# A change to a kernel

A Trainium2 kernel in raw Bass. Each change is traced through the code before it is run; then its result is given, and at the end why.

## The inputs

From the reference program:

~~~python
D_MODEL = 1024
BATCH = 1
SEQ = 256
DEPTH = 2
GRID_W = 64
CTX_LEN = 256
D_MIX = 1024
HEAD_DIM = 64
EPS = 1e-6
A_GROUPS = 4
A_WIDTH = A_GROUPS * HEAD_DIM
CHUNK = 128
B_HEADS = 8
B_KV_HEADS = 2
B_GROUP = B_HEADS // B_KV_HEADS
B_WIDTH = B_HEADS * HEAD_DIM
B_KV_WIDTH = B_KV_HEADS * HEAD_DIM
Q_BLOCK = 128
ATTN_SCALE = HEAD_DIM ** -0.5
ROPE_THETA = 10000.0
HALF_ROT = HEAD_DIM // 2
ROPE_FREQS = HALF_ROT // 2
C_HEADS = 4
C_WIDTH = C_HEADS * HEAD_DIM
M_CHUNK = 128
F_BIAS_LO = 3.0
F_BIAS_HI = 6.0
SPLIT_SIZES = (A_WIDTH, A_WIDTH, A_WIDTH,
               B_WIDTH, B_KV_WIDTH, B_KV_WIDTH, B_WIDTH,
               C_WIDTH, C_WIDTH, C_WIDTH, C_WIDTH, C_WIDTH, 4 * C_HEADS)
D_IN = 3 * A_WIDTH + 2 * B_WIDTH + 2 * B_KV_WIDTH + 5 * C_WIDTH + 4 * C_HEADS
N_MIXERS = 2
N_A_LAYERS = (DEPTH + 1) // 2
N_B_LAYERS = DEPTH // 2
ATTN_SCALE_2 = HEAD_DIM ** -0.5
A_DILATED = ((128, 1), (512, 4), (2048, 16))
A_N_GROUPS = 3
B_HEADS_2 = D_MODEL // HEAD_DIM
def setup_inputs(seed=0):
    out = dict(first_inputs(seed))
    for name, value in second_inputs(seed + 1).items():
        if name != "x":
            out[name + "_2"] = value
    return out
def setup_inputs(seed=0):
    import zlib
    import numpy as np
    out = dict(_drawn_inputs(seed))
    spreads = {}
    factors = {'b_ada': 4.506,
     'g_norm': 5.502,
     'b_s': 8.0,
     'g_q': 8.0,
     'g_k': 8.0,
     'g_head': 8.0,
     'norm_mix_2': 8.0,
     'norm_ffn_2': 4.813,
     'rel_bias_2': 4.696,
     'a_q_norm_2': 8.0,
     'a_k_norm_2': 8.0,
     'b_f_bias_2': 8.0,
     'b_q_norm_2': 8.0,
     'b_k_norm_2': 8.0,
     'router_group_b_2': 7.751,
     'router_expert_b_2': 8.0}
    for name, (base, spread) in spreads.items():
        noise = np.random.default_rng([zlib.crc32(name.encode()), seed]).standard_normal(out[name].shape)
        drawn = base * np.exp(spread * noise) if base else spread * noise
        out[name] = __import__('jax').numpy.asarray(drawn.astype(out[name].dtype))
    for name, factor in factors.items():
        out[name] = (out[name] * factor).astype(out[name].dtype)
    return out
~~~

## The kernel

This version passes the check below. Parts that the changes do not touch are left out, as marked.

~~~python
from contextlib import ExitStack
import numpy as np
import concourse.bass as bass
from concourse import mybir
F32 = mybir.dt.float32
F32R = mybir.dt.float32r
ALU = mybir.AluOpType
ACT = mybir.ActivationFunctionType
AX = mybir.AxisListType
D = 1024
KB = D // 128
T = 4
LAT = (2, 3)
# ... lines 14 to 19 left out
D_IN = 3344
AU, AV, AZ, BQ, BK, BV, BZ, CQ, CK, CV, CO, CZ, CG = 0, 256, 512, 768, 1280, 1408, 1536, 2048, 2304, 2560, 2816, 3072, 3328
RING = 6
SLOT = 2048
GELU = 0.7978845608028654
N_EXP = 16
CONV = 3
FF = 256
PLACES = ((0,), (0, 1), (1,), (1,))
EXPERTS = [(s, e) for e in range(4) for s in (1, 0, 2, 3)]
MOE_UNITS = [(x, t) for x, (s, _) in enumerate(EXPERTS) for t in PLACES[s]]
MOE_ITEMS = [(0, 0), (0, 1)] + [it for x in range(1, N_EXP) for it in ((x, 0), (x, 1), (x - 1, 2))] + [(N_EXP - 1, 2)]
# ... lines 32 to 46 left out
def max_steps(group):
    t0, blocks, _ = group
# ... lines 49 to 94 left out
def build(nc, A, out):
    es = ExitStack()
    with es:
        def sb(name, cols, rows=128):
# ... lines 99 to 101 left out
        X = sb("X", T * D).rearrange("p (t d) -> p t d", t=T)
        xt_at = nc.sbuf_base
        assert xt_at == ring_at + 4 * (RING * SLOT + T * D)
        XT = sb("XT", KB * 512).rearrange("p (k n) -> p k n", k=KB)
        p_at = nc.sbuf_base
        Pf = sb("P", T * D_IN)
        P = Pf.rearrange("p (t d) -> p t d", t=T)
# ... lines 109 to 116 left out
        def split(name, cols, at):
            return nc.alloc_sbuf_tensor_at(name, [128, cols], F32R, offset=at)[:, :]
        WP = split("WP", CONV * 2 * SLOT, p_at).rearrange("p (c s n) -> p c s n", c=CONV, s=2)
        XP = split("XP", 2 * KB * 256, q_at).rearrange("p (s k n) -> p s k n", s=2, k=KB)
        HP = split("HP", 2 * 1024, acc_at).rearrange("p (s n) -> p s n", s=2)
        gr_at = nc.sbuf_base
        GRf = sb("GR", 2 * D)
        GR = GRf.rearrange("p (s d) -> p s d", s=2)
# ... lines 125 to 127 left out
        K = sb("K", NK)
# ... lines 129 to 132 left out
        M2 = sb("M2", 96).rearrange("p (l j) -> p l j", l=2)
        A1 = sb("A1", 32).rearrange("p (l s j) -> p l s j", l=2, s=2)
        A2 = sb("A2", 32).rearrange("p (l s j) -> p l s j", l=2, s=2)
# ... lines 136 to 140 left out
        RB = sb("RB", 40).rearrange("p (l d) -> p l d", l=2)
        RWf = sb("RW", 2 * KB * 20 + 16)
        RW = RWf[:, 0:2 * KB * 20].rearrange("p (l k d) -> p l k d", l=2, k=KB)
# ... lines 144 to 155 left out
        WB = [split(f"WB_{i}", 2048, at).rearrange("p (c s n) -> p c s n", c=2, s=2)
# ... lines 157 to 164 left out
        def bank(b, lo=0, hi=512):
            return ps[:, b * 512 + lo:b * 512 + hi]
        ident = K[:, K_ID:K_ID + 128]
        ones = K[:, K_ONE:K_ONE + 128]
        tri = [K[:, K_U:K_U + 128], K[:, K_L:K_L + 128]]
        mask = [K[:, K_MU:K_MU + 128], K[:, K_ML:K_ML + 128]]
        eps = K[:, K_EPS:K_EPS + 1]
# ... lines 172 to 176 left out
        ss, rstd = sm(4), sm(4)
# ... lines 178 to 188 left out
        warm = sm(1)
# ... lines 190 to 193 left out
        def S(name):
            if name not in sem:
                sem[name] = es.enter_context(nc.semaphore(name))
            return sem[name]
# ... lines 198 to 200 left out
        items = ring_items()
        for name in ("const_in", "rows_in", "rows_late", "x_in", "oh_in", "chain_dve", "chain_act", "pe_freed", "dve_freed",
# ... lines 203 to 209 stand in the diff
                     "groups", "perm_T", "perm_T_sb", "px", "px_act", "px_dve", "lf_abs", "lf_ln", "lf", "cums", "cums_sb", "x_tile", "gained", "moe_y", "yg", "y_rows", "logits_T", "logits_sb",
                     "args_exp", "vw", "kv", "states", "qk", "z", "z_T", "z_T_sb", "from_state", "inter", "num", "num_used"):
# ... lines 212 to 215 left out
            def up(self, name, k=1):
                self.n[name] = self.n.get(name, 0) + k
                return self.n[name]
# ... lines 219 to 226 left out
        def slot(n):
            return ring[:, (n % RING) * SLOT:(n % RING + 1) * SLOT]
        def item_ready(eng, n):
            eng.wait_ge(full[n % RING], 16 * fills[n])
# ... lines 231 to 249 left out
        for n, it in enumerate(flat):
# ... lines 251 to 259 left out
            first = len(it) < 5 or it[4] == 0
# ... lines 261 to 281 left out
                released.append(("outp", outs + tiles - 1 if it[2] == 0 else outs))
# ... lines 283 to 301 left out
        def conv_used(i, m):
            x, part = MOE_ITEMS[m]
            if part == 1:
                return "moe_gu", unit_moe(i, x, PLACES[EXPERTS[x][0]][-1])
            return "w_used", 31 * i + sum(p != 1 for _, p in MOE_ITEMS[:m + 1])
        GI = Pf[:, 13092:13096].bitcast(mybir.dt.int32)
        PM = GR[:, 1, 512:1024].rearrange("p (n t j) -> p n t j", n=2, t=2)
        PMT = GR[:, 1, 0:512].rearrange("p (n t j) -> p n t j", n=2, t=2)
        YG = XT[:, 0:4, :].rearrange("p (n a) d -> p n (a d)", n=2)
        block = es.enter_context(nc.Block())
        @block.sync
        def _(sp):
# ... lines 314 to 342 left out
            while n < len(flat):
# ... lines 344 to 353 left out
                _, layer, x, part = flat[n]
# ... lines 355 to 372 left out
            for t in LAT:
                sp.wait_ge(S("x_tile"), X_MOE[1] - 3 + t)
                sp.dma_start(out[0, (t - 2) * 128:(t - 1) * 128, :], X[:, t, :]).then_inc(S("out_done"), 16)
# ... lines 376 to 382 left out
        O = X[:, 0:2, :].rearrange("p t (k n) -> p (t k) n", n=256)
        NCUM = split("NCUM", 384, q_at + 4 * 4608)
        CUM = Qf[:, 4992:5024].rearrange("p (t h) -> p t h", t=2)
        R = Pf[:, 12288:13056]
        GT = Pf[:, 13056:13088]
# ... lines 388 to 393 stand in the diff
        def released_block(q):
            ch, k = q // 8, q % 8
            return ("b_used", 7 * ch + k + 1) if k < 7 else ("proj", mixer_units(ch))
        def mixer_units(ch):
            first = "awin" if ch < 18 else "bwin"
# ... lines 399 to 404 left out
        rounded = split("rounded", 400, p_at + 4 * 12672)
        def win_block(q):
# ... lines 407 to 409 left out
            cols = slice((k % 4) * w, (k % 4) * w + w)
# ... lines 411 to 435 left out
        def forget_chunks():
            return [(kind, 1024 * a + 512 * h, (FQT[:, 4 * h:4 * h + 4, :], FKT[:, 4 * h:4 * h + 4, :],
                                                 FV[:, :, h, 64:1088].rearrange("p t (h n) -> p t h n", h=8)[:, :, :, 0:64])[a])
                    for a, kind in enumerate("qkv") for h in range(2)]
        def pool_block2(pool):
            def table(part, v, dst, sem_):
                pair, g = v // 3, v % 3
                base = hankel[part, g, 16 * g + 2 * pair:16 * g + 2 * pair + 2, :]
# ... lines 444 to 449 stand in the diff
                table(0, v, HBH[:, v], hk_hi[v])
            for v in range(4):
                table(1, v, HBL[:, v], hk_lo[v])
            for v in range(24):
                pool.wait_ge(S("scores"), UNITS_BLOCK1 + v + 1)
                if v + 6 < 24:
# ... lines 456 to 465 stand in the diff
                act.wait_ge(S("xt_dve"), 4 * n + 2 * half - 2)
                ks = slice(4 * half, 4 * half + 4)
                s_.activation(YP[:, 0, ks], XR[:, ks], ACT.Copy).then_inc(S("y_hi"), 1)
            def high_of(item_kind, chunks, first, n, k):
# ... lines 470 to 478 left out
                s_.activation(block_slot(q)[:, 0], w, ACT.Copy).then_inc(S("b_hi"), 1)
# ... lines 480 to 484 left out
            def qkv(item_kind, chunks, first, gain, beside=None):
                def high(n, k):
                    high_of(item_kind, chunks, first, n, k)
                def transposed(dst, col):
                    for t in range(2):
                        act.wait_ge(S("p2a"), c.up("p2a"))
                        s_.activation(dst[:, :, 128 * t:128 * t + 128],
                                      bank(4 + t).rearrange("p (a n) -> p a n", a=4), ACT.Identity,
                                      scale=G2[:, col:col + 1]).then_inc(S("a2p"), 1)
                def out(kind, dst, t):
                    if kind == "v":
                        evict(dst[:, t, :], lambda b: b)
                    else:
# ... lines 498 to 500 left out
                        s_.activation(Ef[:, 512 * t:512 * t + 512], bank(u % 4), ACT.Square).then_inc(S("evict"), 1)
                act.wait_ge(S("pv"), c.at("units"))
# ... lines 503 to 519 left out
            def dilated_attention(half):
                c.up("row_max", 12)
                for u in range(12):
                    cols = 384 if u % 3 == 0 else 256
                    s_.activation(PB2[:, u % 2, :, 0:cols], exponentials(u, cols), ACT.Exp).then_inc(S("probs"), 1)
                    if half == 0 and u >= 8:
                        high_of("awin", dilated_chunks(1), 9, 0, u - 8)
            def forget_attention():
# ... lines 528 to 531 left out
                for p in range(8):
                    x = exponentials(p, 384)
                    for i in range(2):
                        for b, cols in enumerate((slice(0, 256), slice(256, 384))):
# ... lines 536 to 544 stand in the diff
                        act.wait_ge(S("px"), 8 * i + 8)
                    if m >= CONV:
                        name, value = conv_used(i, m - CONV)
                        act.wait_ge(S(name), value)
                    s_.activation(WP[:, (m + 1) % CONV, 0], slot(first + m), ACT.Copy).then_inc(S("w_hi"), 1)
                def exponential(n):
                    from_dve()
                    s_.activation(R[:, 48:48 + n], R[:, 48:48 + n], ACT.Exp).then_inc(S("a2d"), 1)
                def sorted_tokens(half):
                    for k in range(4 * half, 4 * half + 4, 2):
                        act.wait_ge(S("px"), 8 * i + k + 1)
                        s_.activation(XT[:, k, 0:256], bank(k, 0, 256), ACT.Identity, scale=A2[:, i, 1, k:k + 1],
                                      bias=M2[:, i, 24 + k:25 + k]).then_inc(S("px_act"), 1)
                    act.wait_ge(S("px_act"), 4 * i + 2 * half + 2)
                    act.wait_ge(S("px_dve"), 4 * i + 2 * half + 2)
                    ks = slice(4 * half, 4 * half + 4)
                    s_.activation(XP[:, 0, ks], XT[:, ks, 0:256], ACT.Copy).then_inc(S("x_hi"), 1)
                exponential(8)
# ... lines 563 to 570 stand in the diff
                high(2)
                for x, (s, _) in enumerate(EXPERTS):
                    us = [(2 * (x % 2) + t, unit_moe(i, x, t)) for t in PLACES[s]]
# ... lines 574 to 595 left out
            act.wait_ge(S("pv"), c.at("units"))
# ... lines 597 to 599 left out
            def log_sigmoid():
                act.wait_ge(S("lf_abs"), 1)
                link(s_.activation(BB[:, 0:32], BB[:, 0:32], ACT.Exp, scale=-1.0))
                s_.activation(BB[:, 0:32], BB[:, 0:32], ACT.Ln, bias=ones[:, 0:1]).then_inc(S("lf_ln"), 1)
# ... lines 604 to 607 left out
        def dve_block2(dve, c, invert_rstd, link, to, tt, ts, from_act, from_pe, ada_ops, ada_cols, pending, mods, norm, row_max, split_max, columns_of, out_proj, v):
            def split_x(n, half):
                dve.wait_ge(S("y_hi"), 2 * n + half - 1)
                ks = slice(4 * half, 4 * half + 4)
                tt(YP[:, 1, ks], XR[:, ks], YP[:, 0, ks].bitcast(F32), ALU.subtract).then_inc(S("y_lo"), 1)
            def low_of(item_kind, chunks, first, n, k):
# ... lines 614 to 619 left out
                tt(b[:, 1], w, b[:, 0].bitcast(F32), ALU.subtract).then_inc(S("b_lo"), 1)
# ... lines 621 to 625 left out
            def qkv(item_kind, chunks, first, mod=None, beside={}):
                ops = iter(())
                def low(n, k):
                    low_of(item_kind, chunks, first, n, k)
                    next(ops, None)
# ... lines 631 to 667 left out
            def first_max(mx, hot, x, w):
                link(v.reduce_max(mx, x, AX.X))
                link(tt(hot, x, bc(mx, 4), ALU.is_equal))
# ... lines 671 to 679 stand in the diff
                    tt(b[:, 1], slot(first + m), b[:, 0].bitcast(F32), ALU.subtract).then_inc(S("w_lo"), 1)
                at = [56]
# ... lines 682 to 687 left out
                lg = R[:, 0:40].rearrange("p (t n) -> p t n", t=2)
# ... lines 689 to 697 left out
                c44 = pairs.rearrange("p (g h) -> p g h", g=4)
                pos2 = pos.rearrange("p (n t) -> p n t", n=2)
# ... lines 700 to 707 stand in the diff
                link(v.reduce_max(w, hot, AX.X))
                to("d2p", tt(hot, hot, bc(w, 4), ALU.is_equal))
                to("d2a", tt(p, lg[:, :, 0:4], bc(mx, 4), ALU.subtract))
# ... lines 711 to 727 left out
                link(tt(c44, rows(back, 4), bc(back, 4), ALU.is_gt))
                link(tt(c44, c44, rows(size, 4), ALU.mult))
                link(v.reduce_sum(start, c44, AX.X))
                link(tt(q, bank(3, 4, 12).rearrange("p (t g) -> p t g", t=2), rows(start, 2), ALU.add))
# ... lines 732 to 738 stand in the diff
                link(v.reciprocal(gw, sm_))
                first_max(v1, hot1, e4, w)
                link(v.scalar_tensor_tensor(e4, hot1, NEG, e4, ALU.mult, ALU.add))
                first_max(v2, hot2, e4, w)
                to("d2a", tt(R[:, 48:50], v2, v1, ALU.subtract))
                def sorted_tokens(half):
                    for k in range(4 * half + 1, 4 * half + 4, 2):
                        dve.wait_ge(S("px"), 8 * i + k + 1)
                        v.tensor_scalar(XT[:, k, 0:256], bank(k, 0, 256), A2[:, i, 1, k:k + 1], M2[:, i, 24 + k:25 + k],
                                        ALU.mult, ALU.add).then_inc(S("px_dve"), 1)
                    dve.wait_ge(S("x_hi"), 2 * i + half + 1)
# ... lines 750 to 757 stand in the diff
                from_act()
                link(ts(e1, R[:, 48:50], 1.0, op0=ALU.add))
# ... lines 760 to 772 left out
                def gated(place, n):
                    cols = slice(512 * n, 512 * n + 512)
                    tt(YG[:, place, cols], bank(4 + 2 * place + n), GR[:, 0, cols], ALU.mult).then_inc(S("yg"), 1)
                for x, (s, e) in enumerate(EXPERTS):
# ... lines 777 to 793 left out
                    if x == N_EXP - 2:
                        dve.wait_ge(S("gate_rows_sb"), c.up("gate_rows_sb"))
# ... lines 796 to 809 left out
                    to("x_tile", ins)
# ... lines 811 to 824 left out
            def finals(p, b):
                dve.wait_ge(S("pv"), c.at("pv"))
                link(v.reciprocal(RINV2, b[:, 256:512]))
                to("o_used", tt(O[:, p, :], b[:, 0:256], RINV2, ALU.mult))
            def dilated_attention(half):
# ... lines 830 to 855 left out
                for _ in ops:
                    pass
# ... lines 858 to 863 stand in the diff
                    row_step(p, 8, nm[:, p])
                dve.wait_ge(S("row_log"), c.up("row_log"))
                link(tt(NM2, NM2, RS2, ALU.subtract))
# ... lines 867 to 875 left out
                def out_of(p):
                    dve.wait_ge(S("pv"), c.at("pv"))
                    to("o_used", v.tensor_copy(O[:, p, :], bank(4 + p % 2, 0, 256)))
# ... lines 879 to 886 left out
            norm(LAT, lambda s: A2[:, 0, 0, :], lambda s: M2[:, 0, 0:8], dst=XR)
            entrance("awin", dilated_chunks(0), 0, 1)
            for half in range(2):
# ... lines 890 to 896 stand in the diff
            dve.wait_ge(S("evict"), c.up("evict", 2))
            f = FL.rearrange("p (t h) -> p t h", t=2)
            link(tt(f, f, rows(FB, 2), ALU.add))
# ... lines 900 to 904 left out
            def sums_of_log_sigmoid():
# ... lines 906 to 908 left out
                cums = bank(6, 0, 384)[0:16, :]
                link(v.tensor_copy(NCUM[0:16, :], cums))
# ... lines 911 to 917 stand in the diff
            def passes(dst, x, w, start, stop_):
                for n, (a, b) in enumerate(((0, 0), (0, 1), (1, 0))):
                    ins = mm(dst, x(a), w(b), start=(start and n == 0), stop=(stop_ and n == 2))
                return ins
            def qkv(item_kind, chunks, first, x, mod=False, beside={}):
# ... lines 923 to 927 left out
                for n in range(len(chunks)):
                    us = [c.up("proj") - 1 for _ in range(2)]
                    pe.wait_ge(S("evict"), us[1] - 3)
                    for k in range(8):
# ... lines 932 to 945 left out
                        if k == 5 and before in ("q", "k"):
                            pe.wait_ge(S("o_used"), c.at("o_used"))
# ... lines 948 to 959 left out
                pe.wait_ge(S("a2p"), c.at("a2p"))
            def out_part(kind, g_col):
# ... lines 962 to 968 stand in the diff
                        at = 20 * (KB * i + 4 * r + j)
                        ins = mm(bank(0, 0, 256)[32 * j:32 * j + 32, :], RWf[:, at:at + 32], XT[:, 4 * r + j, 256:512],
                                 start=(r == 0), stop=(r == 1))
# ... lines 972 to 980 left out
                for o, terms in ((bank(3, 0, 4), ((ones, 0), (ones, 1))), (bank(3, 4, 8), ((tri[0], 0),)),
                                 (bank(3, 8, 12), ((ones, 0), (tri[0], 1)))):
                    for n, (a, t) in enumerate(terms):
                        ins = mm(o, a, hot[t], start=(n == 0), stop=(n + 1 == len(terms)))
# ... lines 985 to 996 stand in the diff
                    for t in range(2):
                        ins = tp(bank(2, 256 * n + 128 * t, 256 * n + 128 * t + 128), PM[:, n, t, :])
                ins.then_inc(S("perm_T"), 1)
                def sorted_gates():
                    from_dve()
                    pe.wait_ge(S("px_dve"), 4 * i + 4)
                    for n in range(2):
                        for t in range(2):
                            ins = mm(bank(7, 16 * n, 16 * n + 16), PM[:, n, t, :],
                                     R[:, R_G16 + 16 * t:R_G16 + 16 * t + 16], start=(t == 0), stop=(t == 1))
                    ins.then_inc(S("p2d"), 1)
                def ready(x, part):
# ... lines 1009 to 1014 stand in the diff
                        pe.wait_ge(S("x_lo"), 2 * i + half + 1)
                    for t in PLACES[EXPERTS[x][0]]:
                        for k in range(4):
                            ins = passes(bank(2 * (x % 2) + t),
                                         lambda s: XP[:, s, 4 * half + k, 128 * t:128 * t + 128],
                                         lambda s: w[:, s, k, :],
                                         half == 0 and k == 0, half == 1 and k == 3)
                        if half == 1:
                            ins.then_inc(S("moe_gu"), 1)
                    if half == 0:
                        ins.then_inc(S("w_used"), 1)
                def transposes(x):
                    for t in PLACES[EXPERTS[x][0]]:
                        u = 2 * (x % 2) + t
                        pe.wait_ge(S("moe_hid"), unit_moe(i, x, t))
                        for f in range(2):
                            ins = tp(bank(u, 128 * f, 128 * f + 128), Ef[:, 256 * u + 128 * f:256 * u + 128 * f + 128])
                        ins.then_inc(S("moe_T"), 1)
                def down(x):
                    w = ready(x, 2).rearrange("p s (f n) -> p s f n", f=2)
                    first_, last = {0: 0, 1: 0}, {0: N_EXP - 3, 1: N_EXP - 1}
                    for t in PLACES[EXPERTS[x][0]]:
                        u = 2 * (x % 2) + t
                        pe.wait_ge(S("h_lo"), unit_moe(i, x, t))
                        for n in range(2):
# ... lines 1040 to 1043 left out
                                             x == first_[t] and f == 0, x == last[t] and f == 1)
                            if x == N_EXP - 1:
# ... lines 1046 to 1052 stand in the diff
                    gate_up(x, 0)
                    transposes(x - 1)
                    gate_up(x, 1)
# ... lines 1056 to 1086 left out
            def dilated_attention(half):
                def rows_of(u):
# ... lines 1089 to 1103 left out
                    def bias(b):
# ... lines 1105 to 1110 left out
                def scores_of(u):
# ... lines 1112 to 1115 left out
                    blocks = ((0, 256, 0, 0), (256, 384, 1, 128)) if g == 0 else ((0, 128, 0, 0), (128, 256, 1, 128))
# ... lines 1117 to 1137 left out
                def values_of(u):
                    p, g = u // 3, u % 3
                    pe.wait_ge(S("probs"), probs0 + u + 1)
                    if g == 0 and p >= 2:
                        pe.wait_ge(S("o_used"), used0 + p - 1)
# ... lines 1143 to 1155 left out
                    ins.then_inc(S("pv"), 1)
                probs0 = c.up("probs", 12) - 12
                used0 = c.up("o_used", 4) - 4
                pe.wait_ge(S("rounded"), 2)
# ... lines 1160 to 1171 left out
                for u in range(12):
# ... lines 1173 to 1178 left out
                    if g == 2 and p < 3:
                        if p > 0:
                            pe.wait_ge(S("o_used"), used0 + p)
# ... lines 1182 to 1189 left out
                if half == 1:
                    pe.wait_ge(S("o_used"), used0 + 4)
            def forget_attention():
                def rows_of(p):
                    def bias(b):
# ... lines 1195 to 1201 left out
                def scores_of(p):
                    def bias(b):
# ... lines 1204 to 1207 left out
                def values_of(p):
                    pe.wait_ge(S("probs"), probs0 + p + 1)
                    if p >= 2:
                        pe.wait_ge(S("o_used"), used0 + p - 1)
# ... lines 1212 to 1217 left out
                    ins.then_inc(S("pv"), 1)
                probs0 = c.up("probs", 8) - 8
                used0 = c.up("o_used", 8) - 8
                pe.wait_ge(S("rounded"), 5)
# ... lines 1222 to 1232 left out
                pe.wait_ge(S("o_used"), used0 + 8)
# ... lines 1234 to 1265 left out
        def bc(ap, *shape):
            return ap.unsqueeze(len(ap.shape)).to_broadcast(list(ap.shape) + [shape[0]])
        def rows(ap, n):
            return ap.unsqueeze(1).to_broadcast([ap.shape[0], n] + list(ap.shape[1:]))
        XS = Pf[:, 0:T * D].rearrange("p (t d) -> p t d", t=T)
# ... lines 1271 to 1286 left out
        def _(pool):
# ... lines 1288 to 1291 left out
            nc.gpsimd.tensor_copy(ones_r, ones).then_inc(S("rounded"), 1)
            pool.wait_ge(S("hk_sb"), 1)
            pool.dma_start(hankel.rearrange("a g c j -> c (a g) j"),
                           Qf[0:48, 0:6 * HANKEL].rearrange("c (g j) -> c g j", g=6)).then_inc(S("hk_out"), 16)
            pool.wait_ge(S("hk_out"), 16)
            chained = 1
            def high(q):
                nonlocal chained
                it, w, hi, _ = win_block(q)
                if q % 4 == 0:
                    item_ready(pool, it)
                if q >= 4:
                    name, value = win_block_used(q - 4)
                    pool.wait_ge(S(name), value)
                nc.gpsimd.tensor_copy(hi, w).then_inc(S("chain_pool"), 1)
                chained += 1
            high(0)
            for q in range(56):
# ... lines 1310 to 1313 left out
                nc.gpsimd.tensor_tensor(lo, w, hi.bitcast(F32), ALU.subtract).then_inc(S("win_lo"), 1)
            for l in range(2):
                tiles = slice(0, T) if l == 0 else slice(2, T)
                for half, w in enumerate((CQ, CV)):
                    pool.wait_ge(S("bz_tanh"), 2 * l + half + 1)
                    e, x = P[:, tiles, w:w + 256], P[:, tiles, BZ + 256 * half:BZ + 256 * half + 256]
                    nc.gpsimd.tensor_scalar(e, e, 0.5, 0.5, ALU.mult, ALU.add).then_inc(S("chain_pool"), 1)
# ... lines 1321 to 1331 left out
        def _(act):
            c = Count()
            s_ = nc.scalar
            def link(ins):
                ins.then_inc(S("chain_act"), 1)
                act.wait_ge(S("chain_act"), c.up("chain_act"))
# ... lines 1338 to 1356 left out
            act.dma_start(Pf[0:33, 5000:5000 + 3 * HANKEL], A["bucket_onehot"]).then_inc(S("oh_in"), 16)
# ... lines 1358 to 1362 left out
            s_.activation(silu_c[:, 0:24], VA[:, 0:24], ACT.Tanh, scale=0.5).then_inc(S("silu_e"), 1)
            def roots_ready():
                link(s_.activation(warm, eps, ACT.Sqrt))
            def first_rows():
# ... lines 1367 to 1369 left out
                s_.activation(rstd, ss, ACT.Sqrt, scale=1.0 / D, bias=eps).then_inc(S("a2d"), 1)
# ... lines 1371 to 1374 left out
            def normalized_rows(tiles):
                roots_ready()
                for t in tiles:
                    act.wait_ge(S("x_tile"), c.up("x_tile"))
                    link(s_.activation(XS[:, t, :], X[:, t, :], ACT.Square, accum_out=ss[:, t:t + 1]))
                    s_.activation(rstd[:, t:t + 1], ss[:, t:t + 1], ACT.Sqrt, scale=1.0 / D, bias=eps
                                  ).then_inc(S("a2d"), 1)
# ... lines 1382 to 1384 left out
            def twice_normalized_rows():
                roots_ready()
                for t in LAT:
                    y = XS[:, t - 2, :]
                    act.wait_ge(S("x_tile"), c.up("x_tile"))
                    s_.activation(XS[:, t, :], X[:, t, :], ACT.Square, accum_out=ss[:, t:t + 1]).then_inc(S("a2d"), 1)
# ... lines 1391 to 1399 left out
            def norm(tiles, scale, shift, mods=0, dst=None):
                normalized_rows(tiles)
                if mods:
                    act.wait_ge(S("mods_done"), mods)
                transposed_rows(tiles, scale, shift, dst)
# ... lines 1405 to 1407 left out
            def transposed_block(k, tiles, scale, shift, dst=None):
                act.wait_ge(S("xs_T"), c.up("xs_T", 2) - 1)
                for s in ((0, 1) if len(tiles) == 4 else (0,)):
                    lo, hi = (256, 512) if s == 0 else (0, 256)
                    ins = s_.activation(XT[:, k, lo:hi] if dst is None else dst[:, k, :], bank(k, lo, hi), ACT.Identity,
                                        scale=scale(s)[:, k:k + 1], bias=shift(s)[:, k:k + 1])
                ins.then_inc(S("xt_act"), 1)
            def first_layer_rows(scale, shift):
                def high(k):
                    act.wait_ge(S("xt_act" if k % 2 == 0 else "xt_dve"), k // 2 + 1)
                    s_.activation(XH[:, k], XT[:, k], ACT.Copy).then_inc(S("xt_hi"), 1)
# ... lines 1419 to 1434 left out
            def from_dve():
                act.wait_ge(S("d2a"), c.up("d2a"))
# ... lines 1437 to 1556 left out
        def _(dve):
            c = Count()
            v = nc.vector
            def link(ins):
                ins.then_inc(S("chain_dve"), 1)
                dve.wait_ge(S("chain_dve"), c.up("chain_dve"))
            def to(name, ins):
                ins.then_inc(S(name), 1)
                dve.wait_ge(S(name), c.up(name))
            def tt(out_, a, b, op):
                return v.tensor_tensor(out_, a, b, op)
            def ts(out_, a, s1, s2=None, op0=ALU.mult, op1=ALU.add):
                return v.tensor_scalar(out_, a, s1, s2, op0, op1) if s2 is not None else \
                    v.tensor_scalar(out_, a, s1, None, op0)
# ... lines 1571 to 1652 left out
            def invert_rstd(tiles):
                r_ = rstd[:, tiles[0]:tiles[-1] + 1]
                from_act()
                to("d2a", v.reciprocal(r_, r_))
            def norm(tiles, scale, shift, dst=None):
                for k in range(1, KB, 2):
                    transposed_block(k, tiles, scale, shift, dst)
# ... lines 1660 to 1666 left out
            def first_layer_rows(scale, shift):
                def low(k):
                    dve.wait_ge(S("xt_hi"), k + 1)
                    tt(XL[:, k], XT[:, k], XH[:, k].bitcast(F32), ALU.subtract).then_inc(S("xt_lo"), 1)
# ... lines 1671 to 1821 left out
                    to("o_used", v.tensor_copy(P[:, t0:t0 + 2, BQ + 256 * kv:BQ + 256 * kv + 256],
                                               bank(4).rearrange("p (t n) -> p t n", t=2)))
# ... lines 1824 to 1857 left out
            def out_proj(tiles, side, behind=None):
                dve.wait_ge(S("gate_rows_sb"), c.up("gate_rows_sb", len(set(side(t) for t in tiles))))
                for t in tiles:
                    for n in range(2):
                        u = c.up("outp") - 1
                        dve.wait_ge(S("outp"), u + 1)
                        x = X[:, t, n * 512:n * 512 + 512]
                        to("outp_used", tt(Ef[:, 0:512], bank((u + 2) % 4), GR[:, side(t), n * 512:n * 512 + 512], ALU.mult))
                        ins = tt(x, x, Ef[:, 0:512], ALU.add)
                        if n == 0:
                            link(ins)
                    to("x_tile", ins)
                    (behind or (lambda t: invert_rstd([t])))(t)
# ... lines 1871 to 1916 left out
                to("d2p", v.tensor_copy(Ef[:, 0:512], bank(4)))
# ... lines 1918 to 2067 left out
        def _(pe):
            c = Count()
            mm = nc.tensor.matmul
            def tp(o, i):
                n = i.shape[0]
                return nc.tensor.transpose(o, i, ident[0:n, 0:n])
# ... lines 2074 to 2109 left out
            def norm(tiles, blocks=range(KB)):
                for k in blocks:
                    for t in tiles:
                        if k == 0:
                            pe.wait_ge(S("xs"), c.up("xs"))
                        ins = tp(bank(k, 128 * t, 128 * t + 128), XS[:, t, 128 * k:128 * k + 128])
                    ins.then_inc(S("xs_T"), 1)
                if k == KB - 1:
                    c.up("xt_act", 4)
                    c.up("xt_dve", 4)
                    pe.wait_ge(S("xt_act"), 2)
                    pe.wait_ge(S("xt_dve"), 2)
            def norm_by_tile(tiles):
                complete = c.up("x_tile", len(tiles))
                def transposes(t, blocks):
                    for k in blocks:
                        ins = tp(bank(k, 128 * t, 128 * t + 128), XS[:, t, 128 * k:128 * k + 128])
                        if t == tiles[-1]:
                            ins.then_inc(S("xs_T"), 1)
                for t in tiles[:-1]:
                    pe.wait_ge(S("xs"), c.up("xs"))
                    transposes(t, range(4, KB))
                pe.wait_ge(S("x_tile"), complete)
                for t in tiles[:-1]:
                    transposes(t, range(4))
                pe.wait_ge(S("xs"), c.up("xs"))
                transposes(tiles[-1], range(KB))
                pe.wait_ge(S("xt_act"), c.up("xt_act", 4))
                pe.wait_ge(S("xt_dve"), c.up("xt_dve", 4))
# ... lines 2139 to 2173 left out
            def from_dve(n=1):
                pe.wait_ge(S("d2p"), c.up("d2p", n))
# ... lines 2176 to 2253 left out
            def out_proj(kind, l, tiles, lhs, last_blocks=None):
                pe.wait_ge(S("evict"), c.at("proj"))
                for t in tiles:
                    for n in range(2):
                        its = [index[(kind, l, n * 512, n * 512 + 512, h)] for h in range(2)]
                        u = c.up("outp") - 1
                        if u - outp0[0] >= 4:
                            pe.wait_ge(S("outp_used"), u - 3)
                        b = bank((u + 2) % 4)
                        if last_blocks and u == outp0[0]:
                            project(b, t, its, 0, 512, 512, lhs=lhs, blocks=range(6))
                            last_blocks()
                            pe.wait_ge(S("evict"), c.at("proj"))
                            ins = project(b, t, its, 0, 512, 512, lhs=lhs, blocks=range(6, 8))
                        else:
                            ins = project(b, t, its, 0, 512, 512, lhs=lhs)
                        ins.then_inc(S("outp"), 1)
                outp0[0] = c.at("outp")
# ... lines 2272 to 2482 left out
~~~

## The check

Each version is built for the chip and then run in the instruction-level simulator with its race detector on. The run must end, and the outputs must be finite and agree with the reference within bounds. A version can fail by a data race, a semaphore race, a deadlock, NaN or inf, wrong values, a read of memory that it has not written, or a refusal by the build. The simulator fills memory that was never written with NaN and refuses most reads of bytes that still belong to an earlier tile.

## Change 1, to the kernel above

~~~diff
--- before.py
+++ after.py
@@ -203,7 +203,7 @@
                      "vec_T", "vec_cols", "silu_e", "silu_done", "ada_sums", "ada_cols", "mods_done",
                      "sq_sum", "xs", "xs_T", "xt_act", "xt_dve", "proj", "evict", "a2d", "d2a", "p2d", "d2p",
                      "p2a", "a2p", "row_scores", "row_max", "row_sum", "row_log", "max_rows", "max_T", "shift_rows", "scores", "probs",
-                     "pv", "o_used", "rounded", "gate_rows", "gate_rows_sb", "yT", "yT_act", "yT_dve", "outp", "hk_ps", "hk_sb", "hk_out", "hk_in",
+                     "pv", "o_used", "xs_hi", "xs_lo", "w0_hi", "w0_lo", "rounded", "gate_rows", "gate_rows_sb", "yT", "yT_act", "yT_dve", "outp", "hk_ps", "hk_sb", "hk_out", "hk_in",
                      "moe_gu", "moe_exp", "moe_hid", "moe_T", "moe_hT", "w_hi", "w_lo", "w_used", "h_lo", "x_hi", "x_lo",
                      "out_done", "chain_pool", "gf_in", "rel_in", "moe_dve", "vec_in", "ada_used", "ada_rows_sb", "ada_sums_done", "ada_cols0", "x_in_0", "x_in_1", "x_in_2", "x_in_3",
                      "bz_tanh", "bz_silu", "zm_exp", "b_hi", "b_lo", "b_used", "y_hi", "y_lo", "gains", "xt_hi", "xt_lo", "win_lo", "win_used",
@@ -388,6 +388,11 @@
         HBH = split("HBH", 3072, q_at).rearrange("p (b h s) -> p b h s", b=6, h=2)
         HBL = split("HBL", 2048, q_at + 4 * 3072).rearrange("p (b h s) -> p b h s", b=4, h=2)
         FL = Z
+        XSH = split("XSH", 2048, p_at).rearrange("p (t d) -> p t d", t=2)
+        XSL = split("XSL", 2048, p_at + 4 * 2048).rearrange("p (t d) -> p t d", t=2)
+        XSF = Pf[:, 2048:4096].rearrange("p (t d) -> p t d", t=2)
+        PM_r = WB[0][:, 1, 1].rearrange("p (n t j) -> p n t j", n=2, t=2)
+        C_E = [Pf[:, 13104 + 20 * i:13124 + 20 * i] for i in range(2)]
         XR = Pf[:, 4096:6144].rearrange("p (k n) -> p k n", k=KB)
         def block_slot(q):
             return WB[q % 4 // 2][:, q % 2]
@@ -444,6 +449,10 @@
                 cols = 256 if g == 0 else 128
                 src = bass.AP(tensor=base.tensor, offset=base.offset, ap=[[1, 128], [HANKEL, 2], [1, cols]])
                 pool.dma_start(dst[:, :, 0:cols], src.bitcast(F32R)).then_inc(sem_, 16)
+            def low_rows(i):
+                for t in range(2):
+                    pool.wait_ge(S("xs_hi"), 2 * i + t + 1)
+                    nc.gpsimd.tensor_tensor(XSL[:, t], XSF[:, t], XSH[:, t].bitcast(F32), ALU.subtract).then_inc(S("xs_lo"), 1)
             pool.wait_ge(S("x_tile"), X_BLOCK1)
             nc.gpsimd.tensor_copy(jrev, K[:, K_J:K_J + 128]).then_inc(S("rounded"), 1)
             for v in range(6):
@@ -456,10 +465,12 @@
                     table(0, v + 6, HBH[:, v % 6], hk_hi[v % 6])
                 if v + 4 < 24:
                     table(1, v + 4, HBL[:, v % 4], hk_lo[v % 4])
+            low_rows(0)
             pool.wait_ge(S("x_tile"), X_MOE[0])
             nc.gpsimd.tensor_copy(ident_r, ident).then_inc(S("rounded"), 1)
             nc.gpsimd.tensor_copy(rounded[:, 128:384], K[:, K_MU:K_MU + 256]).then_inc(S("rounded"), 1)
             nc.gpsimd.tensor_copy(both, K[:, K_H:K_H + 16]).then_inc(S("rounded"), 1)
+            low_rows(1)
         def act_block2(act, c, link, norm, transposed_rows, evict, from_dve, rstd_small, exponentials, row_sums, row_logs, gate_rows_out, s_):
             def split_x(n, half):
                 act.wait_ge(S("xt_act"), 4 * n + 2 * half - 2)
@@ -536,9 +547,32 @@
                             ins = s_.activation(PB2[:, p % 2, i, cols], x[:, i, cols], ACT.Exp,
                                                 bias=CUM[:, b, 2 * p + i:2 * p + i + 1])
                     ins.then_inc(S("probs"), 1)
+            def root_of_squares(t):
+                link(s_.activation(XS[:, t, :], X[:, t, :], ACT.Square, accum_out=ss[:, t:t + 1]))
+                s_.activation(rstd[:, t:t + 1], ss[:, t:t + 1], ACT.Sqrt, scale=1.0 / D, bias=eps).then_inc(S("a2d"), 1)
+            def high_rows(t):
+                from_dve()
+                link(s_.activation(XSF[:, t - 2], X[:, t, :], ACT.Identity, scale=rstd[:, t:t + 1]))
+                s_.activation(XSH[:, t - 2], XSF[:, t - 2], ACT.Copy).then_inc(S("xs_hi"), 1)
             def moe(i):
-                norm(LAT, lambda s: A2[:, i, 1, :], lambda s: M2[:, i, 24:32])
+                link(s_.activation(warm, eps, ACT.Sqrt))
+                act.wait_ge(S("x_tile"), c.up("x_tile"))
+                root_of_squares(2)
+                high_rows(2)
+                for k in range(0, KB, 2):
+                    act.wait_ge(S("xs_T"), c.up("xs_T", 2) - 1)
+                    s_.activation(XT[:, k, 256:512], bank(k, 256, 512), ACT.Identity, scale=A2[:, i, 1, k:k + 1]
+                                  ).then_inc(S("xt_act"), 1)
+                act.wait_ge(S("x_tile"), c.up("x_tile"))
+                root_of_squares(3)
+                high_rows(3)
                 first = index[("moe", i, 0, 0)]
+                def first_high():
+                    item_ready(act, first)
+                    for k in range(4):
+                        cols = slice(512 * k, 512 * k + 512)
+                        s_.activation(WP[:, 1, 0, cols], slot(first)[:, cols], ACT.Copy
+                                      ).then_inc(S("w0_hi" if k < 3 else "w_hi"), 1)
                 def high(m):
                     item_ready(act, first + m)
                     if m == 2:
@@ -563,8 +597,8 @@
                 gate_rows_out(1)
                 exponential(2)
                 sorted_tokens(0)
-                high(0)
                 sorted_tokens(1)
+                first_high()
                 act.wait_ge(S("perm_T"), i + 1)
                 s_.activation(GR[:, 1, 0:512], bank(2), ACT.Copy).then_inc(S("perm_T_sb"), 1)
                 high(1)
@@ -671,9 +705,25 @@
                 link(tt(hot, hot, rows(K[:, K_W4:K_W4 + 4], 2), ALU.mult))
                 link(v.reduce_max(w, hot, AX.X))
                 link(tt(hot, hot, bc(w, 4), ALU.is_equal))
+            def shift_logits():
+                for i in range(2):
+                    x = R[:, 56 + 160 * i:216 + 160 * i].rearrange("p (k n) -> p k n", k=KB)
+                    link(tt(x, RW[:, i], bc(M2[:, i, 24:32], 20), ALU.mult))
+                    link(v.reduce_sum(C_E[i], x.rearrange("p k n -> p n k"), AX.X))
             def moe(i):
-                norm(LAT, lambda s: A2[:, i, 1, :], lambda s: M2[:, i, 24:32])
+                for k in range(1, KB, 2):
+                    dve.wait_ge(S("xs_T"), c.up("xs_T", 2))
+                    ts(XT[:, k, 256:512], bank(k, 256, 512), A2[:, i, 1, k:k + 1], op0=ALU.mult).then_inc(S("xt_dve"), 1)
                 first = index[("moe", i, 0, 0)]
+                def first_low():
+                    for k in range(4):
+                        cols = slice(512 * k, 512 * k + 512)
+                        if k < 3:
+                            dve.wait_ge(S("w0_hi"), 3 * i + k + 1)
+                        else:
+                            dve.wait_ge(S("w_hi"), 48 * i + 1)
+                        tt(WP[:, 1, 1, cols], slot(first)[:, cols], WP[:, 1, 0, cols].bitcast(F32), ALU.subtract
+                           ).then_inc(S("w0_lo" if k < 3 else "w_lo"), 1)
                 def low(m):
                     dve.wait_ge(S("w_hi"), 48 * i + m + 1)
                     b = WP[:, (m + 1) % CONV]
@@ -700,8 +750,13 @@
                 W4 = K[:, K_W4:K_W4 + 4]
                 dve.wait_ge(S("logits_T"), i + 1)
                 to("logits_sb", v.tensor_copy(R[:, R_LOGITS:R_LOGITS + 256], bank(0, 0, 256)))
+                link(tt(C_E[i], bank(7, 64, 84), RB[:, i, :], ALU.add))
+                invert_rstd([3])
                 from_pe()
-                link(tt(lg, bank(1, 0, 64).rearrange("p (t n) -> p t n", t=2)[:, :, 0:20], rows(RB[:, i, :], 2), ALU.add))
+                for t in range(2):
+                    ins = v.scalar_tensor_tensor(lg[:, t], bank(1, 32 * t, 32 * t + 20), rstd[:, 2 + t:3 + t], C_E[i],
+                                                 ALU.mult, ALU.add)
+                link(ins)
                 link(v.reduce_max(mx, lg[:, :, 0:4], AX.X))
                 link(tt(hot, lg[:, :, 0:4], bc(mx, 4), ALU.is_equal))
                 link(tt(hot, hot, rows(W4, 2), ALU.mult))
@@ -732,7 +787,7 @@
                 link(tt(q, q, hot, ALU.mult))
                 link(v.reduce_sum(pos2[:, 0, :], q, AX.X))
                 link(ts(pos2[:, 1, :], pos2[:, 0, :], -128.0, op0=ALU.add))
-                to("d2p", tt(GR[:, 1, 512:1024].rearrange("p (m j) -> p m j", m=4), rows(bank(2, 0, 128), 4),
+                to("d2p", tt(WB[0][:, 1, 1].rearrange("p (m j) -> p m j", m=4), rows(bank(2, 0, 128), 4),
                              bc(pos, 128), ALU.is_equal))
                 from_act()
                 link(v.reduce_sum(sm_, p, AX.X))
@@ -750,8 +805,8 @@
                     ks = slice(4 * half, 4 * half + 4)
                     tt(XP[:, 1, ks], XT[:, ks, 0:256], XP[:, 0, ks].bitcast(F32), ALU.subtract).then_inc(S("x_lo"), 1)
                 sorted_tokens(0)
-                low(0)
                 sorted_tokens(1)
+                first_low()
                 link(tt(q, hot, rows(back, 2), ALU.mult))
                 link(v.reduce_sum(place, q, AX.X))
                 link(tt(q, rows(W4, 2), bc(place, 4), ALU.is_equal))
@@ -858,6 +913,9 @@
                 dve.wait_ge(S("ada_cols"), c.at("ada") + 3)
                 for n, ch in enumerate(chunks):
                     columns_of("ada2", 1, ch, bank(6, 8 * n, 8 * n + 8))
+            def first_inverted(t):
+                if t == 2:
+                    invert_rstd([2])
             def forget_attention():
                 nm = NM2.rearrange("p (i q t) -> p q i t", i=2, t=2)
                 for p in range(8):
@@ -890,7 +948,8 @@
                 qkv("awin", dilated_chunks(half), 9 * half, range(6 * half, 6 * half + 3))
                 dilated_attention(half)
             mods("ada2", 1)
-            out_proj(LAT, lambda t: 0)
+            shift_logits()
+            out_proj(LAT, lambda t: 0, first_inverted)
             moe(0)
             norm(LAT, lambda s: A2[:, 1, 0, :], lambda s: M2[:, 1, 0:8], dst=XR)
             entrance("bwin", forget_chunks(), 18, 2)
@@ -911,7 +970,7 @@
                 to("cums_sb", tt(NCUM[32:48, :], cums, NCUM[0:16, :].bitcast(F32), ALU.subtract))
             qkv("bwin", forget_chunks(), 18, beside={0: log_sigmoid, 2: sums_of_log_sigmoid})
             forget_attention()
-            out_proj(LAT, lambda t: 0)
+            out_proj(LAT, lambda t: 0, first_inverted)
             moe(1)
         def pe_block2(pe, c, mm, tp, ada, norm_by_tile, unit, project, from_dve, head, max_rows_transposed, row_bank, gate_rows, out_proj, gate_sets):
             gate_sets[0] = 1
@@ -962,7 +1021,20 @@
                 gate_rows([g_col])
                 out_proj(kind, 0, LAT, lambda kb, t: O[:, kb, 128 * (t - 2):128 * (t - 1)])
             def moe(i):
-                norm_by_tile(LAT)
+                complete = c.up("x_tile", 2)
+                def transposes(t, blocks):
+                    for k in blocks:
+                        ins = tp(bank(k, 128 * t, 128 * t + 128), X[:, t, 128 * k:128 * k + 128])
+                        if t == 3:
+                            ins.then_inc(S("xs_T"), 1)
+                pe.wait_ge(S("x_tile"), complete - 1)
+                transposes(2, range(4, KB))
+                mm(bank(7, 64, 84), ones, C_E[i], start=True, stop=True)
+                pe.wait_ge(S("x_tile"), complete)
+                transposes(2, range(4))
+                transposes(3, range(KB))
+                pe.wait_ge(S("xt_act"), c.up("xt_act", 4))
+                pe.wait_ge(S("xt_dve"), c.up("xt_dve", 4))
                 first = index[("moe", i, 0, 0)]
                 for r in range(2):
                     for j in range(4):
@@ -985,12 +1057,14 @@
                 ins.then_inc(S("p2d"), 1)
                 gate_rows([M2[:, i, 40:48]])
                 from_dve()
+                pe.wait_ge(S("xs_lo"), 2 * i + 2)
                 for k in range(KB):
                     if k == 4:
                         pe.wait_ge(S("gate_rows_sb"), 3 + 2 * i + 2)
                     for t in range(2):
-                        ins = mm(bank(k, 0, 256).rearrange("p (n j) -> p n j", n=2), XS[:, 2 + t, 128 * k:128 * k + 128],
-                                 PM[:, :, t, :], start=(t == 0), stop=(t == 1))
+                        for n, part in enumerate((XSH, XSL)):
+                            ins = mm(bank(k, 0, 256).rearrange("p (n j) -> p n j", n=2), part[:, t, 128 * k:128 * k + 128],
+                                     PM_r[:, :, t, :], start=(t == 0 and n == 0), stop=(t == 1 and n == 1))
                     ins.then_inc(S("px"), 1)
                 pe.wait_ge(S("px_act"), 4 * i + 2)
                 for n in range(2):
@@ -1009,6 +1083,18 @@
                     m = MOE_ITEMS.index((x, part))
                     pe.wait_ge(S("w_lo"), 48 * i + m + 1)
                     return WP[:, (m + 1) % CONV]
+                def first_gate_up():
+                    w = WP[:, 1].rearrange("p s (k n) -> p s k n", k=4)
+                    pe.wait_ge(S("x_lo"), 2 * i + 1)
+                    for k in range(4):
+                        if k < 3:
+                            pe.wait_ge(S("w0_lo"), 3 * i + k + 1)
+                        else:
+                            pe.wait_ge(S("w_lo"), 48 * i + 1)
+                        for t in PLACES[EXPERTS[0][0]]:
+                            ins = passes(bank(t), lambda s: XP[:, s, k, 128 * t:128 * t + 128], lambda s: w[:, s, k, :],
+                                         k == 0, False)
+                    ins.then_inc(S("w_used"), 1)
                 def gate_up(x, half):
                     w = ready(x, half).rearrange("p s (k n) -> p s k n", k=4)
                     if x == 0:
@@ -1046,7 +1132,7 @@
                                 ins.then_inc(S("moe_y"), 1)
                     if x < N_EXP - 1:
                         ins.then_inc(S("w_used"), 1)
-                gate_up(0, 0)
+                first_gate_up()
                 sorted_gates()
                 gate_up(0, 1)
                 for x in range(1, N_EXP):
~~~

### Trace

1. The hunks in order.
- Semaphores xs_hi, xs_lo, w0_hi, w0_lo are added.
- New views: XSH (F32R, P columns 0:2048), XSL (F32R, 2048:4096), XSF (F32 of Pf, 2048:4096), PM_r = WB[0][:, 1, 1], C_E = Pf[13104:13124] and Pf[13124:13144].
- Pool: low_rows writes XSL from XSF and XSH, called once per MoE layer.
- ACT: moe drops norm, adds root_of_squares, high_rows, even-k eviction to XT, first_high in four 512-column pieces in place of high(0).
- DVE: shift_logits, odd-k eviction, first_low in place of low(0), C_E rewritten from bank(7, 64, 84), invert_rstd([3]), logits by scalar_tensor_tensor.
- DVE: the permutation is written to WB[0][:, 1, 1] instead of GR[:, 1, 512:1024].
- DVE: out_proj gets first_inverted.
- PE: transposes of X replace norm_by_tile, a ones matmul of C_E goes into bank 7, the sort matmuls use XSH, XSL and PM_r, and first_gate_up replaces gate_up(0, 0).

2. The move of the permutation. Before the change DVE wrote `GR[:, 1, 512:1024].rearrange("p (m j) -> p m j", m=4)`. These are exactly the bytes of `PM = GR[:, 1, 512:1024]`. After the change the write is `tt(WB[0][:, 1, 1].rearrange(...), rows(bank(2, 0, 128), 4), bc(pos, 128), ALU.is_equal)`, and the definition of PM is unchanged. PM had three readers on PE:
- the sort matmuls, now moved to `PM_r[:, :, t, :]`;
- `tp(bank(2, 256 * n + 128 * t, ...), PM[:, n, t, :])` before perm_T, unchanged;
- `mm(bank(7, 16 * n, 16 * n + 16), PM[:, n, t, :], R[...])` in sorted_gates, unchanged.

Does WB[0][:, 1, 1] alias PM? It is columns 1536:2048 of WB_0, with c=2, s=2, n=512. The addresses `at` are left out at line 157. GR holds 2048 columns from gr_at. If WB_0 were placed at gr_at, columns 1536:2048 would be GR[:, 1, 512:1024] exactly, since 1024 + 512 = 1536.

3. Testing that alias. The kernel records `gr_at = nc.sbuf_base` just before GR, as it records p_at, q_at, acc_at and xt_at, which serve split(). No printed line other than the WB list could use gr_at, although XH and XL are defined out of sight. GR and WB_0 have the same size, 2048 columns. Of the four 512-column blocks of WB_0, the change picks the one whose offset equals that of PM. These facts agree with WB_0 lying at gr_at, so PM_r is the F32R name of PM's bytes. The two remaining readers then get the same ones and zeros, which no rounding alters. The alias is inferred, because the deciding line is left out. Without it, the transposes would read stale bytes.

4. a2d and d2a counts, layer i. ACT: x_tile, Square, Sqrt raises a2d (first). DVE out_proj at t=2 runs `to("x_tile")`, then invert_rstd([2]): from_act, then `to("d2a")`. high_rows(2) consumes that d2a. At t=3, first_inverted does nothing. ACT raises the second a2d after x_tile for t=3, and DVE takes it in invert_rstd([3]). Both sides see two a2d and two d2a before exponential(8), in the same order. The Square writes XS[:, t] = P columns 2048:4096, which is XSF[:, t-2]. It is linked before XSF is written, and XSF is linked before the Copy to XSH.

5. Deadlock test. ACT finishes high_rows(2), then waits on xs_T. xs_T needs PE's `x_tile >= complete`, which DVE raises without ACT. ACT waits xs_T at base+1, 3, 5, 7 for k=0, 2, 4, 6, and DVE waits base+2, 4, 6, 8. PE raises eight, for t=3 and k=0..7. PE waits four xt_act and four xt_dve, computes logits_T, and DVE reaches invert_rstd([3]). By then ACT has raised a2d and waits on d2a. PE's `xs_lo >= 2*i+2` needs xs_hi 2i+2 from high_rows(3), which precedes exponential(8). Pool's low_rows(0) follows the table loop and precedes its wait on X_MOE[0]. No cycle forms. The counters for xs skip this norm on PE and on its producer in the removed norm; part of that producer is left out.

6. PSUM, PE entry. After `x_tile >= complete - 1`, PE transposes into banks 4..7, columns 256:384, while out_proj uses `bank((u + 2) % 4)`, banks 0..3. Banks 0..3 are written after `complete`, which follows DVE's last out_proj read. The earlier readers of banks 4..7 (attention, gate rows) stand before out_proj in DVE's chain. The C_E matmul in bank 7 with start=True clears bits, not data, as the Trainium skill's "PSUM — Partial Sum Buffer" states. The t=2 transpose in columns 256:384 survives, and nothing accumulates onto it. Bank 7's eviction is k=7, on DVE. The read of bank(7, 64, 84) follows logits_T, which PE issues after that matmul. Matmuls complete in program order, per that page. The next PE write to bank 7 (sort k=7) follows `from_dve()`. gate_rows is left out.

7. C_E. shift_logits writes C_E through linked instructions before out_proj, so x_tile orders it before PE's read. DVE's overwrite follows logits_T. Columns 13104:13144 clear GI (13092:13096) and GT, and fit in 13376. `rounded` starts at 12672 and ends at 13072. The scratch for i=1 is R[216:376], P columns 12504:12664, below it. Whether attention keeps live data in that part of R is left out. M2[:, 1] is filled by the time `mods("ada2", 1)` runs, just before. Values: logits = rstd · (X·A2 @ RW) + Σ shift·RW + RB, and the ones matmul sums over partitions. This equals the old form. In the two scalar_tensor_tensor calls only one tensor input is in PSUM. Only the second is linked, they write disjoint halves, and DVE is in-order.

8. XSL in place over XSF. Pool reads XSF and XSH after xs_hi and writes the same elements on the same partitions. PE reads after xs_lo. XSH is WP[:, 0, 0] and XSL is WP[:, 0, 1]. Slot 0 is first written at m=2, behind `act.wait_ge(S("px"), 8 * i + 8)`, and low(2) follows w_hi. That closes the reuse. In layer 1 the next norm rewrites XS after x_tile of the MoE. Slot 1 (4096:8192) takes first_high, later in ACT's order than the old high(0). Pool output to an F32R tensor has the same form as `nc.gpsimd.tensor_tensor(lo, w, hi.bitcast(F32), ...)`. DVE already writes WB through `tt(b[:, 1], ...)`.

9. Sort matmuls. Both operands are F32R. Four matmuls per bank, with start only at t=0, n=0, give hi+lo times one-hot over both tiles. px still rises once per k, eight per layer.

10. First weight item. ACT raises w0_hi three times and w_hi once. DVE waits 3i+1..3i+3 and 48i+1, and raises w0_lo three times and w_lo once. PE mirrors this, so the 48 per layer hold. EXPERTS[0] = (1, 0) has places 0 and 1, so banks 0 and 1, each with start at k=0. The wait `x_lo >= 2i+1` follows x_hi, which follows px_act and px_dve 4i+2, freeing banks 0..3. w_used rises once, as before. The ring slot release for this item is left out. If it hangs on w_lo or w_hi, the last piece raises it behind the first three on an in-order queue.

11. Weighing. Counts, bank order and arithmetic close on printed lines. The riskiest access is the unchanged read of PM after the write moved to WB[0][:, 1, 1]. It is ordered by `to("d2p", ...)` and `from_dve()`, and its value depends on WB_0 at gr_at, which the matching offsets support. If that alias fails, wrong values follow; a race through an unseen wait is next. The version is expected to pass.

Verdict before the run: it passes the check (chance of passing: 66 in 100).

### Result

The version read memory that it had not written, or went out of bounds.

~~~text
RuntimeError: Attempt to read data for sbuf tensor GR (id: 15) accessed memory that's potentially conflicting with
  - WB_0_53 (line 118, 
~~~

## Trying a fix

The refused read goes through tensor GR (id 15). The other tensor is WB_0_53, with line 118, the allocation in `split`; the rest of the message is cut. GR columns 1536:2048 are `PM = GR[:, 1, 512:1024]`. The change moved the one-hot write to `WB[0][:, 1, 1]`, which hands those bytes to WB_0, but the perm_T transposes and the `mm` of `sorted_gates` still read `PM`. Of these two readers, the transposes come first on PE after the write. Equal addresses do not suffice: the refused read must name the tensor that wrote last. PM must become a float32 view of WB_0. Changing its one definition mends both readers and keeps `PM_r` for the sort. PMT and `GR[:, 0, cols]` are likely still written through GR. XSH and XSL are read through their own names.

~~~diff
--- before.py
+++ after.py
@@ -306,5 +306,5 @@
             return "w_used", 31 * i + sum(p != 1 for _, p in MOE_ITEMS[:m + 1])
         GI = Pf[:, 13092:13096].bitcast(mybir.dt.int32)
-        PM = GR[:, 1, 512:1024].rearrange("p (n t j) -> p n t j", n=2, t=2)
+        PM = WB[0][:, 1, 1].bitcast(F32).rearrange("p (n t j) -> p n t j", n=2, t=2)
         PMT = GR[:, 1, 0:512].rearrange("p (n t j) -> p n t j", n=2, t=2)
         YG = XT[:, 0:4, :].rearrange("p (n a) d -> p n (a d)", n=2)
~~~

Both remaining float32 readers of the permutation now name the tensor that DVE wrote, with the same 512 columns and order, and ones and zeros survive rounding. No count, wait or space total changes, and WB is defined before PM. `bitcast(F32)` on an F32R view is already used for subtractions. The remaining risk is a second fault behind the first, such as live data in the scratch columns of R or an unseen reader of the old rows; it weighs moderately. Chance of passing: 81 in 100.

The patched version passed the check.

The run confirms that reading PM through WB_0 passes the check; the patched version was not run on a chip. If WB_0 starts at `gr_at`, as is likely, the patch leaves addresses, instructions and waits as they were and only quiets the check. It gives up nothing of the change, and the printed code shows no other place to mend. The message as cut does not name the refused read; the printed order on PE puts the perm_T transposes before the call of `sorted_gates()`.

## Why change 1 failed

The check's own statement decides the case, not a skill page: most reads of bytes that still belong to another tensor are refused, whatever values they hold. Before the change both readers were protected by DVE's `tt(GR[:, 1, 512:1024]..., ALU.is_equal)`, which wrote the bytes under GR just before. If WB_0 starts at `gr_at`, only the checker objects; that placement is likely but not printed, and no run on a chip is shown.

The trace in hindsight. Step 2 found the place: the write moved and two readers of PM did not. Step 3 closed it wrongly: "so PM_r is the F32R name of PM's bytes. The two remaining readers then get the same ones and zeros". It asked only whether the values are right. The diff shows what it passed over: the removed `tt` was the only printed write of that range under GR, and ACT's copy covers `GR[:, 1, 0:512]` only. A refused read thus follows from the alias itself.

Step 11 was therefore incomplete in treating only "If that alias fails" as the danger to this read. The race it ranked next did not show: the patched version changes one definition and no wait. Step 5 overstates one point: DVE does not raise `x_tile >= complete` "without ACT", since `invert_rstd([2])` waits on ACT's first a2d before t=3. ACT has raised it before it waits on xs_T, so no cycle forms.

To carry over. When a write moves to another tensor allocated over the same SBUF bytes, such as an F32R `split` view, list every reader of the old name and check that each reads through the tensor that wrote last. Equal addresses make the values right but do not satisfy the simulator's ownership check.
